# A change to a kernel

A Trainium2 kernel in raw Bass. Each change is traced through the code before it is run; then its result is given, and at the end why.

## The inputs

From the reference program:

~~~python
D_MODEL = 2048
BATCH = 1
SEQ = 512
DEPTH = 1
DEC_BATCH = 8
DEC_SEQ = 8
PAST_LEN = 2048
PAGE_SIZE = 128
MIX_WIDTH = D_MODEL
ATTN_WIDTH = MIX_WIDTH // 2
CONV_DIM = MIX_WIDTH - ATTN_WIDTH
HEAD_DIM = 64
N_HEADS = ATTN_WIDTH // HEAD_DIM
KV_HEADS = 4
Q_PER_KV = N_HEADS // KV_HEADS
KV_WIDTH = KV_HEADS * HEAD_DIM
N_BRANCH = 3
BLOCK = 64
N_SEL = 16
WINDOW = 512
CONV_W = 3
D_FF = 4 * D_MODEL
ALPHA = (2.0 * DEPTH) ** 0.25
BETA = (8.0 * DEPTH) ** -0.25
LN_EPS = 1e-5
Q_BLOCK = 32
NEG = -1e30
FORCED_SCORE = 1e9
PROJ_SPLITS = (ATTN_WIDTH, 2 * KV_WIDTH, 2 * KV_WIDTH, 2 * KV_WIDTH, N_HEADS * N_BRANCH, CONV_DIM, CONV_DIM, CONV_DIM)
PROJ_WIDTH = sum(PROJ_SPLITS)
kernel_name = 'nsa_shortconv_hymba_deepnorm_step'
_drawn_inputs = setup_inputs
def setup_inputs(seed: int = 0) -> dict:
    key = jax.random.key(seed)
    ks = jax.random.split(key, 20)
    nrm = jax.random.normal
    f32 = jnp.float32
    n_pages = PAST_LEN // PAGE_SIZE
    n_pool = (DEC_BATCH * n_pages * 5) // 4
    win_buf = min(WINDOW, PAST_LEN)
    page_table = jax.random.permutation(ks[6], n_pool)[:DEC_BATCH * n_pages].reshape(DEC_BATCH, n_pages).astype(jnp.int32)
    return {
        'x_prompt': nrm(ks[0], (BATCH, SEQ, D_MODEL), f32),
        'x_sample': nrm(ks[1], (DEC_BATCH, DEC_SEQ, D_MODEL), f32),
        'cache_cmp': nrm(ks[2], (DEPTH, n_pool, PAGE_SIZE, 2, KV_HEADS, HEAD_DIM), f32),
        'cache_slc': nrm(ks[3], (DEPTH, n_pool, PAGE_SIZE, 2, KV_HEADS, HEAD_DIM), f32),
        'cache_win': nrm(ks[4], (DEPTH, DEC_BATCH, win_buf, 2, KV_HEADS, HEAD_DIM), f32),
        'state_conv': nrm(ks[5], (DEPTH, DEC_BATCH, CONV_W - 1, CONV_DIM), f32),
        'page_table': page_table,
        'w_in': nrm(ks[7], (DEPTH, D_MODEL, PROJ_WIDTH), f32) * D_MODEL ** -0.5,
        'w_cmp_k': (1.0 + 0.1 * nrm(ks[8], (DEPTH, BLOCK, HEAD_DIM), f32)) / BLOCK,
        'w_cmp_v': (1.0 + 0.1 * nrm(ks[9], (DEPTH, BLOCK, HEAD_DIM), f32)) / BLOCK,
        'conv_w': nrm(ks[10], (DEPTH, CONV_W, CONV_DIM), f32) * CONV_W ** -0.5,
        'w_out': nrm(ks[11], (DEPTH, MIX_WIDTH, D_MODEL), f32) * (MIX_WIDTH ** -0.5 * BETA),
        'ln1_g': 1.0 + 0.02 * nrm(ks[12], (DEPTH, D_MODEL), f32),
        'ln1_b': 0.02 * nrm(ks[13], (DEPTH, D_MODEL), f32),
        'w_mlp1': nrm(ks[14], (DEPTH, D_MODEL, D_FF), f32) * D_MODEL ** -0.5,
        'w_mlp2': nrm(ks[15], (DEPTH, D_FF, D_MODEL), f32) * (D_FF ** -0.5 * BETA),
        'ln2_g': 1.0 + 0.02 * nrm(ks[16], (DEPTH, D_MODEL), f32),
        'ln2_b': 0.02 * nrm(ks[17], (DEPTH, D_MODEL), f32),
    }
def setup_inputs(seed=0):
    import zlib
    import numpy as np
    out = dict(_drawn_inputs(seed))
    spreads = {}
    factors = {'cache_cmp': 6.808,
     'cache_slc': 5.639,
     'w_cmp_k': 8.0,
     'w_cmp_v': 8.0,
     'ln1_g': 2.784,
     'ln1_b': 2.677,
     'ln2_g': 2.906,
     'ln2_b': 2.826}
    for name, (base, spread) in spreads.items():
        noise = np.random.default_rng([zlib.crc32(name.encode()), seed]).standard_normal(out[name].shape)
        drawn = base * np.exp(spread * noise) if base else spread * noise
        out[name] = jnp.asarray(drawn.astype(out[name].dtype))
    for name, factor in factors.items():
        out[name] = (out[name] * factor).astype(out[name].dtype)
    return out
~~~

## The kernel

This version passes the check below. Parts that the changes do not touch are left out, as marked.

~~~python
from contextlib import ExitStack
import numpy as np
import concourse.bass as bass
from concourse import mybir
ALU = mybir.AluOpType
ACT = mybir.ActivationFunctionType
AX = mybir.AxisListType
F32 = mybir.dt.float32
F32R = mybir.dt.float32r
I32 = mybir.dt.int32
U32 = mybir.dt.uint32
P = 128
D = 2048
TP = 512
NB, TS = 8, 8
TN = NB * TS
T = TP + TN
TH = T // 2
PAGE, NPAGE = 128, 16
PAST = PAGE * NPAGE
WIN = 512
HD = 64
G, R = 4, 4
BLK = 64
NBLK = PAST // BLK
PBLK = TP // BLK
NSEL = 16
FORCED = 3
CONV = 1024
# ... lines 30 to 32 left out
SCALE = HD ** -0.5
ALPHA = 2.0 ** 0.25
KT = D // P
PT_TOK = TP // P
C_Q, C_KV, C_G, C_XIN = 0, 1024, 2560, 2608
C_BG, C_CG = C_XIN + CONV, C_XIN + 2 * CONV
NG = 3 * G * R
NKV = 12
KV_CMP, KV_SLC, KV_WIN = 0, 4, 8
NCONV = CONV // P
S_GATE = 0
S_CONV = 1
S_Q = S_CONV + 3 * NCONV
S_KV = S_Q + 8
S_OUT = S_KV + NKV
# ... lines 48 to 60 left out
XU = 4 * (PT_TOK + 1)
UNITS = PT_TOK * G * R
ROWW = 2 * G * HD
class Names:
    pass
class Chain:
    def __init__(self, eng, sem):
        self.eng, self.sem, self.n, self.loop = eng, sem, 0, 0
    def __call__(self, ins):
        ins.then_inc(self.sem, 1)
        self.n += 1
        return self
    def wait(self):
        self.eng.wait_ge(self.sem, self.loop + self.n)
    def turns(self, count, per_turn):
        start, outer = self.n, self.loop
        with self.eng.Fori(0, count) as i:
# ... lines 78 to 85 left out
def build(nc, x_prompt, x_sample, cache_cmp, cache_slc, cache_win, state_conv, page_table, w_in, w_cmp_k,
          w_cmp_v, conv_w, w_out, ln1_g, ln1_b, w_mlp1, w_mlp2, ln2_g, ln2_b,
# ... lines 88 to 90 left out
    with ctx:
        def sem(name):
            return ctx.enter_context(nc.semaphore(name))
        base = -(-nc.sbuf_base // 64) * 64
        W0 = base
        A0 = W0 + 6 * 8192
        B0 = A0 + 2 * KT * T * 4
        C0 = B0 + (8 + NKV) * T * 4
        K0 = C0 + KT * T * 4
        fixed = [K0]
        def at(name, offset, shape, dt=F32):
            return nc.alloc_sbuf_tensor_at(name, shape, dt, offset=offset)
# ... lines 103 to 110 left out
        x_hi = at("x_hi", A0, [P, KT, T], F32R)
        x_lo = at("x_lo", A0 + KT * T * 4, [P, KT, T], F32R)
        x_rows = at("x_rows", B0, [P, PT_TOK + 1, D])
        gath = [at(f"gath{i}", B0 + 16384 * i, [P, GROW, ROWW]) for i in range(2)]
        wcmp = at("wcmp", B0 + 32768, [P, 2, GROW, HD])
        part = [at(f"part{i}", B0 + 36864 + 2048 * i, [P, ROWW]) for i in range(2)]
        q_t = at("q_t", B0, [P, R, 2, T])
        kv_t = at("kv_t", B0 + 8 * T * 4, [P, NKV, T])
        x_t = at("x_t", C0, [P, KT, T])
        mix = at("mix", C0, [P, KT, T])
        xin = at("xin", C0, [P, T])
        ZW = 2 + TP + NB * (2 + TS)
        zpad = at("zpad", C0 + 2304, [P, ZW])
        fir = at("fir", C0 + 4736, [P, ZW])
        cmp_t0 = at("cmp_t0", C0 + 7168, [P, NB, 4, NBLK])
        gates0 = at("gates0", C0 + 11264, [P, T])
        st_in = at("st_in", A0, [2 * NB, CONV])
        zl_rows = at("zl_rows", C0, [2 + 2 * NB, CONV])
        kvn = at("kvn", W0, [P, PT_TOK + 1, NKV * P])
        qbd = at("qbd", W0 + 30720, [P, NB, 2, P])
        cmp_t = at("cmp_t", W0 + 38912, [P, NB, 4, NBLK])
        causal = at("causal", W0 + 43008, [P, 2 * TP - P])
        same = at("same", W0 + 46592, [P, P])
        tok_of = at("tok_of", W0 + 47104, [P, TS])
        grp_of = at("grp_of", W0 + 47136, [P, G])
        pair_of = at("pair_of", W0 + 47168, [P, 2 * R * 2])
        before = at("before", W0 + 47232, [P, TS])
# ... lines 138 to 142 left out
        kn = at("kn", W0 + 51264, [P, 2, 2, TN])
# ... lines 144 to 146 left out
        gtmp = at("gtmp", X0 + 2048, [P, 3, TN])
        tmp = at("tmp", C0 + 13568, [P, 2, PBLK, BLK])
# ... lines 149 to 151 left out
        vcn = at("vcn", X0 + 12032, [PBLK, G * HD])
        vbd = at("vbd", X0 + 14080, [P, 2 * R, P])
# ... lines 154 to 173 left out
        assert X0 + 65536 <= B0
        wb = [at(f"wb{i}", W0 + 8192 * (1 - i), [P, WIN // P, ROWW]) for i in range(2)]
        sS = [at("sS0", W0 + 16384, [P, NS_COLS]), at("sS1", B0, [P, NS_COLS])]
        vn = [at(f"vn{i}", B0 + 10304 + 2048 * i, [TS, 2, G * HD]) for i in range(2)]
        kT = [at(f"kT{i}", B0 + 14400 + 4096 * i, [P, 2, 512]) for i in range(2)]
        NPB = 22
        sT = at("sT", B0 + 22592, [P, NPB, P])
        sq_ = [at(f"qb{i}", B0 + 33856 + 1024 * i, [P, 2, P]) for i in range(2)]
        sst = [at(f"sst{i}", B0 + 35904 + 64 * i, [P, 3, 2]) for i in range(2)]
        smx = [at(f"smx{i}", B0 + 36032 + 64 * i, [P, 8]) for i in range(2)]
        mix_hi = at("mix_hi", A0, [P, KT, T], F32R)
        mix_lo = at("mix_lo", A0 + KT * T * 4, [P, KT, T], F32R)
        h_hi = at("h_hi", A0, [P, KT, T], F32R)
        h_lo = at("h_lo", A0 + KT * T * 4, [P, KT, T], F32R)
        x_r = at("x_r", B0, [P, KT, T])
        h_t = at("h_t", C0, [P, KT, T])
        f_hi = at("f_hi", B0, [P, CT, T], F32R)
        f_lo = at("f_lo", B0 + CT * T * 4, [P, CT, T], F32R)
        Y0 = B0 + KT * T * 4
# ... lines 193 to 196 left out
        o_rows = [at(f"o_rows{i}", A0 + 8192 * i, [P, D]) for i in range(PT_TOK + 1)]
        ident = const("ident", [P, P])
        means = const("means", [P, P])
        sel8 = const("sel8", [P, P // GROW])
        pars = const("pars", [88, P])
        pars_t = const("pars_t", [P, 88])
        st_t = const("st_t", [P, NCONV, NB, 2])
        zlast = const("zlast", [P, NCONV, 2 + 2 * NB])
        pt_i = const("pt_i", [NPAGE // 2, 2 * NB], I32)
        pt_f = const("pt_f", [NPAGE // 2, 2 * NB])
        w_of = const("w_of", [NPAGE // 2, 1])
        spread = const("spread", [NPAGE // 2, P])
        p_of = const("p_of", [P, 1])
        idx = const("idx", [P, NGATH], U32)
        idx1 = [const(f"idx1{i}", [P, 1], U32) for i in range(4)]
        h_sum = const("h_sum", [P, T])
        w_rows = at("w_rows", A0 + 4096, [BLK, 4 * HD])
        wt = const("wt", [P, 2, BLK])
        LN1G, LN1B, LN2G, LN2B, CW = 0, KT, 2 * KT, 3 * KT, 4 * KT
        ps = ctx.enter_context(nc.psum_tensor("ps", [P, 8, 512], F32))
        def banks(a, n, cols):
            return ps[:, a:a + n, 0:cols]
        def flat(a, cols, rows=P):
            return ps[0:rows, a:a + 2, :].rearrange("p b c -> p (b c)")[:, 0:cols]
        x_dram = nc.dram_tensor("x_scratch", [P, KT * T], F32).ap()
        cmp_rows = cache_cmp.rearrange("o n (s j) c g d -> (o n s) (j c g d)", j=GROW)
        slc_rows = cache_slc.rearrange("o n (s j) c g d -> (o n s) (j c g d)", j=GROW)
        w_in_v = w_in[0].rearrange("(kt p) n -> p kt n", p=P)
        w_q_v = w_in[0][:, C_Q:C_Q + 1024].rearrange("(kt p) (a gl r d) -> p kt a gl r d", p=P, a=2, gl=2, r=R)
        s_par = sem("s_par")
# ... lines 227 to 242 stand in the diff
        s_q, s_qk, s_mx, s_ex, s_sc, s_pt_, s_pe, s_pv, s_of = (sem(n) for n in
            ("s_q", "s_qk", "s_mx", "s_ex", "s_sc", "s_ptr", "s_pe", "s_pv", "s_of"))
        s_sg = [sem(f"s_sg{i}") for i in range(4)]
# ... lines 246 to 258 stand in the diff
            rows = gath[v][:, :, m * G * HD:(m + 1) * G * HD].rearrange("p j (g d) -> p j g d", g=G)
# ... lines 260 to 273 stand in the diff
                for dst, src in halves:
                    sp.dma_start(dst, src).then_inc(s_w[s % 2], 16)
            def by_k(s, src):
                _, kt, n = src.shape
                dst = w_raw[s % 2][:, :].rearrange("p (k n) -> p k n", n=n)
                return [(dst[:, h:h + kt // 2, :], src[:, h:h + kt // 2, :]) for h in (0, kt // 2)]
            def q_halves(s, a, r):
                dst = w_raw[s % 2][:, :].rearrange("p (k gl n) -> p k gl n", gl=2, n=HD)
                return [(dst[:, :, gl, :], w_q_v[:, :, a, gl, r, :]) for gl in range(2)]
            def conv_cols(u, c):
                return w_in_v[:, :, bass.ds((C_XIN, C_CG, C_BG)[u] + c * P, P)]
            load(S_GATE, by_k(0, w_in_v[:, :, C_G:C_G + P]))
# ... lines 286 to 291 stand in the diff
                sp.dma_start(wcmp[:, m, :, :].rearrange("p j d -> p (j d)"),
# ... lines 293 to 299 stand in the diff
            with sp.Fori(1, NCONV // 2) as i:
                for u in range(6):
                    load(S_CONV + u, by_k(S_CONV + u, conv_cols(u % 3, 2 * i + u // 3)), it=6 * i)
            with sp.Fori(0, R) as r:
                for a in range(2):
                    load(S_Q + a, q_halves(S_Q + a, a, r), it=2 * r)
            with sp.Fori(0, NKV // 2) as i:
                for u in range(2):
                    load(S_KV + u, by_k(S_KV + u, w_in_v[:, :, bass.ds(C_KV + u * P + i * (2 * P), P)]), it=2 * i)
            sp.wait_ge(s_zlv, 1)
            sp.dma_start(new_conv_prompt.rearrange("o b j n -> (o b j) n"), zl_rows[0:2, :]).then_inc(s_zout, 16)
            sp.dma_start(new_conv_sample.rearrange("o b j n -> (o b j) n"), zl_rows[2:2 + 2 * NB, :]).then_inc(s_zout, 16)
# ... lines 312 to 317 left out
            for m, out in ((KV_CMP, new_cmp_sample), (KV_SLC, new_slc_sample)):
                sp.dma_start(out[0].rearrange("b t c g d -> (b t) (c g d)"), kvn[0:TN, PT_TOK, m * P:m * P + ROWW]).then_inc(s_kvout, 16)
            sp.dma_start(new_win_sample[0].rearrange("b t c g d -> b t (c g d)")[:, WIN - TS:WIN, :],
                         kvn[0:TN, PT_TOK, KV_WIN * P:KV_WIN * P + ROWW]).then_inc(s_kvout, 16)
# ... lines 322 to 329 left out
            sp.wait_ge(s_of, 2 * R + 2)
# ... lines 331 to 336 left out
            with sp.Fori(0, NB // 2) as i:
                for h in range(2):
                    load_window(h, i)
            w_att_v = w_out[0][0:CONV, :].rearrange("(a gl r d) n -> a gl d r n", a=2, gl=2, r=R)
            w_cnv_v = w_out[0][CONV:2 * CONV, :].rearrange("(k p) n -> p k n", p=P)
            def out_loads(s, i, u):
                n = bass.ds(i * (2 * P) + u * P, P)
                dst = w_raw[s % 2]
                loads = [(dst[gl * HD:(gl + 1) * HD, 0:CONV].rearrange("p (r a n) -> p r a n", r=R, a=2)[:, :, a, :],
                          w_att_v[a, gl][:, :, n]) for a in range(2) for gl in range(2)]
                return loads + [(dst[:, CONV:2 * CONV].rearrange("p (k n) -> p k n", n=P), w_cnv_v[:, :, n])]
# ... lines 348 to 351 left out
            sp.dma_start(x_r[:, :, :].rearrange("p k t -> p (k t)"), x_dram).then_inc(s_xr, 16)
            with sp.Fori(1, KT // 2) as i:
# ... lines 354 to 357 left out
            with sp.Fori(0, NCHUNK) as c:
                with sp.Fori(0, CT // 2) as i:
                    for u in range(2):
                        load(S_MLP + u, by_k(S_MLP + u, w1_v[:, :, bass.ds(c * CHUNK + i * (2 * P) + u * P, P)]), it=16 * c + 2 * i)
                with sp.Fori(0, CT // 2) as i:
# ... lines 363 to 366 left out
            for n in range(XU):
                q, t = n // (PT_TOK + 1), n % (PT_TOK + 1)
                cols = slice(q * 512, (q + 1) * 512)
                sp.wait_ge(o_cp[n % 2], n // 2 + 1)
                if t < PT_TOK:
                    sp.dma_start(y_prompt[0, t * P:(t + 1) * P, cols], o_rows[t][:, cols]).then_inc(s_out, 16)
                else:
                    sp.dma_start(y_sample.rearrange("b t d -> (b t) d")[:, cols], o_rows[t][0:TN, cols]).then_inc(s_out, 16)
            sp.wait_ge(s_out, 16 * (1 + XU))
            sp.wait_ge(s_zout, 32)
        @block.gpsimd
        def _(pool):
            pc = Chain(pool, s_pool)
            pc(nc.gpsimd.memset(ident[:, :], 0.0))
# ... lines 381 to 384 left out
            pc(nc.gpsimd.affine_select(out=ident[:, :], in_=ident[:, :], compare_op=ALU.not_equal, fill=1.0,
# ... lines 386 to 401 left out
            pool.wait_ge(s_tr, XU)
# ... lines 403 to 413 left out
            def cmp_v(i, v):
                pool.wait_ge(s_gath[v], 16 + 16 * i)
                times_cmp(nc.gpsimd, v, 1).then_inc(s_vmul, 1)
            cmp_gather(0, 0)
            with pool.Fori(0, NGATH // 2 - 1) as i:
# ... lines 419 to 424 left out
            pool.wait_ge(s_acc, 2 + S_Q)
# ... lines 426 to 432 left out
            for br in range(3):
                pc(nc.gpsimd.affine_select(out=gexp[:, br, :].rearrange("c (h t) -> c h t", t=TS),
                                           in_=gexp[:, br, :].rearrange("c (h t) -> c h t", t=TS),
                                           compare_op=ALU.not_equal, fill=1.0, base=-br,
                                           pattern=[[-3, G * R], [0, TS]], channel_multiplier=1))
            pc(nc.gpsimd.affine_select(out=cbias[:, :, :], in_=cbias[:, :, :], compare_op=ALU.is_ge, fill=NEG,
                                       base=1 - BLK, pattern=[[P, PT_TOK], [-BLK, PBLK]], channel_multiplier=1))
# ... lines 440 to 470 left out
            pool.wait_ge(s_of, 2 + 2 * R)
# ... lines 472 to 474 left out
            with pool.Fori(1, NB // 2) as i:
# ... lines 476 to 478 left out
        def split_hi(act, s, pairs=0):
            act.wait_ge(s_w[s % 2], raw_in(s, pairs))
            act.wait_ge(s_gemm, s + 1 + 2 * pairs)
            nc.scalar.activation(w_hi[s % 2][:, :], w_raw[s % 2][:, :], ACT.Copy).then_inc(s_hi, 1)
        def split_lo(dve, s, pairs=0):
            dve.wait_ge(s_hi, s + 1 + 2 * pairs)
            nc.vector.tensor_tensor(w_lo[s % 2][:, :], w_raw[s % 2][:, :], w_hi[s % 2][:, :].bitcast(F32),
                                    ALU.subtract).then_inc(s_lo, 1)
        def acc(s):
            return banks(2 * (s % 2), 2, TH)
        def y_copy(eng, n):
            q, t = n // (PT_TOK + 1), n % (PT_TOK + 1)
            rows = P if t < PT_TOK else TN
            eng.wait_ge(o_tr, n + 1)
            dst, src = o_rows[t][0:rows, q * 512:(q + 1) * 512], ps[0:rows, n % 8, :]
            if n % 2:
                nc.scalar.activation(dst, src, ACT.Copy).then_inc(o_cp[1], 1)
            else:
                nc.vector.tensor_copy(dst, src).then_inc(o_cp[0], 1)
        @block.scalar
        def _(act):
            split_hi(act, S_GATE)
            def x_parts_act(t, n, q):
# ... lines 502 to 508 stand in the diff
                    x_parts_act(t, P, q)
            for q in range(4):
                x_parts_act(PT_TOK, TN, q)
            split_hi(act, S_CONV)
            act.wait_ge(s_gate, 1)
            nc.scalar.activation(gates0[0:NG, :], gates0[0:NG, :], ACT.Sigmoid).then_inc(s_gate, 1)
            with act.Fori(0, (S_OUT - 2) // 2) as i:
# ... lines 516 to 518 left out
            for t in range(PT_TOK + 1):
                n = P if t < PT_TOK else TN
                act.wait_ge(s_kvT, t + 1)
                nc.scalar.activation(kvn[0:n, t, :].rearrange("p (b c) -> p b c", b=3), ps[0:n, 3 * (t % 2):3 * (t % 2) + 3, :], ACT.Copy).then_inc(s_kvn, 1)
# ... lines 523 to 527 left out
            nc.scalar.activation(pct[:, :], ps[:, 0, :], ACT.Copy).then_inc(s_a, 1)
            act.wait_ge(s_one, 9)
            nc.scalar.activation(pcts[:, :, :].rearrange("p b n -> p (b n)"), flat(5, NB * P, NBLK), ACT.Copy).then_inc(s_a, 1)
            act.wait_ge(s_one, 10)
            nc.scalar.activation(vcs[:, :, :, :].rearrange("p (c b) a n -> p c (b a n)", c=4), ps[0:NBLK, 0:4, :], ACT.Copy).then_inc(s_a, 1)
            act.wait_ge(s_zout, 32)
            for j in range(2 * R):
                act.wait_ge(s_one, 11 + j)
                nc.scalar.activation(mix[:, j, 0:TP], ps[:, j % 4, :], ACT.Copy).then_inc(s_a, 1)
# ... lines 537 to 543 left out
            def p_q(a, r):
                nc.scalar.activation(pq[a][:, :], q_t[:, bass.ds(r, 1), a, 0:TP].rearrange("p r t -> p (r t)"), ACT.Copy, scale=SCALE).then_inc(s_q, 1)
            def p_act(r, last):
                for u in range(16):
# ... lines 548 to 550 left out
                    nc.scalar.activation(pT[u % 2][:, 0:2 * nk, :].rearrange("p x q -> p (x q)"), flat(4, 2 * nk * P), ACT.Copy).then_inc(s_pe, 1)
# ... lines 552 to 562 left out
            with act.Fori(0, R - 1) as r:
                p_act(r, False)
            p_act(R - 1, True)
            def k_copy(h, i, c):
# ... lines 567 to 569 left out
                nc.scalar.activation(kT[kp][:, :, :], banks(2 * kp, 2, 512), ACT.Copy).then_inc(t_ke, 1)
# ... lines 571 to 576 left out
            def p_copy(h, i, g):
# ... lines 578 to 580 left out
                if g < 5:
                    nc.scalar.activation(sT[:, 4 * g:4 * g + 4, :].rearrange("p x q -> p (x q)"), ps[:, bank, :], ACT.Copy).then_inc(t_pe, 1)
                else:
                    nc.scalar.activation(sT[0:TS, 20:22, :].rearrange("p x q -> p (x q)"), ps[0:TS, bank, 0:2 * P], ACT.Copy).then_inc(t_pe, 1)
# ... lines 585 to 600 left out
            with act.Fori(0, NB // 2 - 1) as i:
# ... lines 602 to 606 left out
            with act.Fori(0, KT // 2) as i:
                for v in range(2):
                    k = bass.ds(2 * i + v, 1)
                    nc.scalar.activation(mix_hi[:, k, :], mix[:, k, :], ACT.Copy).then_inc(s_mhi, 1)
            split_hi(act, S_OUT + 1)
            with act.Fori(0, KT // 2 - 1) as i:
# ... lines 613 to 616 left out
            def norm_act(turn, b0, split):
                with act.Fori(0, KT // 2) as i:
# ... lines 619 to 624 left out
                with act.Fori(0, KT // 2) as i:
# ... lines 626 to 632 left out
            norm_act(0, LN1B, True)
            def hidden_act(s, v, c, i):
# ... lines 635 to 638 left out
                nc.scalar.activation(f_hi[:, bass.ds(2 * i + v, 1), :], fs[v][:, :], ACT.Copy).then_inc(f_h, 1)
            def chunk_act(c, last):
                with act.Fori(0, CT // 2) as i:
# ... lines 642 to 644 left out
                with act.Fori(0, CT // 2 - last) as i:
                    for u in range(2):
                        split_hi(act, S_MLP + CT + u + 2, 8 * c + i)
            with act.Fori(0, NCHUNK - 1) as c:
                chunk_act(c, 0)
            chunk_act(NCHUNK - 1, 1)
            norm_act(1, LN2B, False)
            for n in range(1, XU, 2):
                y_copy(act, n)
        @block.vector
        def _(dve):
            dc = Chain(dve, s_dve)
# ... lines 657 to 662 stand in the diff
            dc.wait()
            nc.vector.tensor_scalar(pt_f[:, :], pt_f[:, :], w_of[:, 0:1], None, ALU.subtract).then_inc(s_pt, 1)
            dve.wait_ge(s_pre, 1)
            nc.vector.tensor_scalar(idx[:, :], ps[:, 4, 0:NGATH], 16.0, p_of[:, 0:1], ALU.mult, ALU.add).then_inc(s_idx, 1)
            dve.wait_ge(s_pre, 2)
# ... lines 668 to 685 stand in the diff
                return [(a[:, 0, :], 0), (a[:, 1, 0:TP - TH], TH), (a[:, 1, TP - TH:TH], TP)]
            def done(s, it=0):
                dve.wait_ge(s_gemm, s + 3 + it)
            dve.wait_ge(s_xsave, 16)
            dve.wait_ge(s_xlo, XU)
            dc(nc.vector.memset(zpad[:, 0:2], 0.0))
            done(S_GATE)
            nc.vector.tensor_copy(gates0[0:NG, :].rearrange("p (h t) -> p h t", h=2), acc(S_GATE)[0:NG, :, :]).then_inc(s_gate, 1)
            dve.wait_ge(s_gate, 1)
# ... lines 695 to 704 left out
            def conv_z(s, it, c):
                done(s, it)
                for src, t0 in pieces(s):
                    if t0 < TP:
                        dc(nc.vector.tensor_tensor(zpad[:, 2 + t0:2 + t0 + src.shape[1]], src, xin[:, t0:t0 + src.shape[1]], ALU.mult))
                    else:
                        dc(nc.vector.tensor_tensor(sample(zpad, 2, TS), src.rearrange("p (b t) -> p b t", b=NB),
# ... lines 712 to 717 left out
                taps = [pars_t[:, bass.ds(CW + j * NCONV + c, 1)] for j in range(3)]
# ... lines 719 to 722 left out
            def conv_y(s, it, c):
                done(s, it)
                dc.wait()
                out = mix[:, bass.ds(NCONV + c, 1), :].rearrange("p c t -> p (c t)")
                for src, t0 in pieces(s):
                    if t0 < TP:
                        dc(nc.vector.tensor_tensor(out[:, t0:t0 + src.shape[1]], src, fir[:, t0:t0 + src.shape[1]], ALU.mult))
                    else:
                        dc(nc.vector.tensor_tensor(out[:, TP:T].rearrange("p (b t) -> p b t", b=NB),
                                                   src.rearrange("p (b t) -> p b t", b=NB), fir_sample(), ALU.mult))
                dc.wait()
                dve.sem_inc(s_acc, 1)
            def compress(i, v):
# ... lines 736 to 739 left out
                dve.wait_ge(s_vmul, v + 1 + 4 * i)
# ... lines 741 to 749 left out
            split_lo(dve, S_CONV + 1)
            for i in dc.turns(NCONV // 2, 30):
                for u in range(6):
# ... lines 753 to 759 left out
                    split_lo(dve, s + 2, 3 * i)
                    if u in (0, 1, 3, 4):
                        compress(i, (0, 1, None, 2, 3)[u])
                    if u == 3:
                        keep_cmp(i, 0)
                    if u == 5:
                        keep_cmp(i, 1)
# ... lines 767 to 778 stand in the diff
                    split_lo(dve, S_KV + u + 2, i)
            for m in range(2):
                keep_pair(m)
                dve.wait_ge(s_acc, 2 + S_KV + 2 * m + 2)
                rows = kv_t[:, KV_CMP + 2 * m:KV_CMP + 2 * m + 2, 0:TP].rearrange("p a (n l) -> p a n l", l=BLK)
                dc(nc.vector.tensor_tensor(tmp[:, :, :, :], rows, wt[:, m, :].unsqueeze(1).unsqueeze(1).broadcast_to([P, 2, PBLK, BLK]), ALU.mult))
# ... lines 785 to 787 left out
            with dve.Fori(2, NKV // 2 - 1) as i:
                keep_pair(i)
            keep(kv_t[:, NKV - 2, :], S_KV + NKV - 2, 0)
            keep(kv_t[:, NKV - 1, :], S_KV + NKV - 1, 0)
            dc(nc.vector.memset(qbd[:, :, :, :], 0.0))
            dve.wait_ge(s_mask, 1)
            dc(nc.vector.tensor_reduce(tok_of[:, :], ident[:, :].rearrange("p (x t) -> p t x", t=TS), AX.X, ALU.add))
            dc(nc.vector.tensor_reduce(grp_of[:, :], ident[:, :].rearrange("p (g x) -> p g x", g=G), AX.X, ALU.add))
            dc(nc.vector.tensor_reduce(pair_of[:, :], ident[:, :].rearrange("p (j n) -> p j n", n=PBLK), AX.X, ALU.add))
            dc(nc.vector.tensor_reduce(before[:, :], tri[:, :, :].rearrange("p x t -> p t x"), AX.X, ALU.add))
            dc(nc.vector.tensor_copy(e8[:, :].rearrange("n (x m) -> n x m", m=PBLK),
                                     ident[0:PBLK, 0:PBLK].unsqueeze(1).broadcast_to([PBLK, P // PBLK, PBLK])))
            dc.wait()
            for g in range(G):
                dc(nc.vector.tensor_scalar(same[:, g * 32:(g + 1) * 32].rearrange("p (r t) -> p r t", r=R),
                                           tok_of[:, :].unsqueeze(1).broadcast_to([P, R, TS]), grp_of[:, g:g + 1], None, ALU.mult))
            for m in range(2):
                dc(nc.vector.tensor_scalar(nmask[:, m, :], before[:, :], NEG, None, ALU.mult))
            for gl in range(2):
                half = slice(gl * HD, (gl + 1) * HD)
                dc(nc.vector.tensor_copy(kbd[half, :, gl * PBLK:(gl + 1) * PBLK], kc[half, 0:2, :]))
                for a in range(2):
                    g = 2 * a + gl
                    dc(nc.vector.tensor_scalar(qbd[half, :, a, g * 32:(g + 1) * 32].rearrange("p b (r t) -> p b r t", r=R),
# ... lines 812 to 819 left out
            dc(nc.vector.tensor_tensor(gtmp[:, :, :].rearrange("p m (b t) -> p (m b) t", t=TS),
                                       ps[:, 7, 0:3 * TN].rearrange("p (x t) -> p x t", t=TS),
# ... lines 822 to 829 left out
            nc.vector.tensor_copy(vcn[:, :], ps[0:PBLK, 0, 0:G * HD]).then_inc(s_b, 1)
# ... lines 831 to 841 left out
            nc.vector.tensor_tensor(heads, heads, st1[:, :].unsqueeze(2).broadcast_to([P, PT_TOK * 16, PBLK]), ALU.subtract).then_inc(s_b, 1)
# ... lines 843 to 847 left out
            nc.vector.tensor_tensor(ss[:, :, :], seqs, st3[:, :].unsqueeze(2).broadcast_to([P, NB, NBLK]), ALU.subtract).then_inc(s_b, 1)
            dve.wait_ge(s_one, 6)
            for a in range(2):
                last = nc.vector.tensor_tensor(
                    vbd[:, a:2 * R:2, :].rearrange("p r (g d) -> p r g d", g=2),
                    ps[:, 3, a * P:(a + 1) * P].rearrange("p (g d) -> p g d", g=2).unsqueeze(1).broadcast_to([P, R, 2, HD]),
                    pair_of[:, :].rearrange("p (r a g) -> p a r g", a=2, g=2)[:, a].unsqueeze(3).broadcast_to([P, R, 2, HD]), ALU.mult)
# ... lines 855 to 862 left out
            for i in range(PT_TOK):
                dc(nc.vector.tensor_tensor(st1[:, i * 16:(i + 1) * 16].rearrange("p (r a g) -> p r a g", r=R, a=2),
                                           st2[:, i * 16:(i + 1) * 16].rearrange("p (r a g) -> p r a g", r=R, a=2),
                                           gn[:, i, :].rearrange("p (a g r m) -> p m r a g", a=2, g=2, r=R)[:, 0], ALU.mult))
# ... lines 867 to 886 left out
            each(lambda b, row: nc.vector.max(m8[:, b, :], row))
            each(lambda b, row: nc.vector.match_replace(row, m8[:, b, :], row, -2.0))
            each(lambda b, row: nc.vector.max(m5[:, b, :], row))
            dc(nc.vector.memset(m5[:, :, NSEL - FORCED - 8:8], -1.0))
            dc.wait()
            each(lambda b, row: nc.vector.match_replace(row, m5[:, b, :], row, -2.0))
# ... lines 893 to 897 left out
            outs = flat(4, NB * P).rearrange("p (b a g x) -> p b a g x", b=NB, a=2, g=2)
            for gl in range(2):
                for a in range(2):
                    half = slice(gl * HD, (gl + 1) * HD)
                    dc(nc.vector.tensor_copy(mix[half, a:2 * R:2, TP:T].rearrange("p r (b t) -> p b r t", b=NB),
                                             outs[half, :, a, gl, :].rearrange("p b (r t) -> p b r t", r=R)))
            dve.wait_ge(s_a, 5 + 2 * R)
# ... lines 905 to 984 left out
            def s_out_add(h, i):
                dve.wait_ge(t_pv, 12 + 6 * h + 6 + 12 * i)
                for gl in range(2):
                    half = slice(gl * HD, (gl + 1) * HD)
                    tile = mix[half, 0:2 * R, bass.ds(16 * i + TP + TS * h, TS)].rearrange("p (r a) t -> p a r t", a=2)
                    last = nc.vector.tensor_tensor(
                        tile, tile, ps[half, 6, 0:P].rearrange("p (a g r t) -> p g a r t", a=2, g=2, r=R)[:, gl], ALU.add)
                last.then_inc(t_of, 1)
            def dve_phase(k, p, place=None):
# ... lines 994 to 1004 left out
                if place == "last P":
                    split_lo(dve, S_OUT)
# ... lines 1007 to 1017 left out
            with dve.Fori(0, KT // 2) as i:
                for v in range(2):
                    k = bass.ds(2 * i + v, 1)
                    dve.wait_ge(s_mhi, v + 1 + 2 * i)
                    nc.vector.tensor_tensor(mix_lo[:, k, :], mix[:, k, :], mix_hi[:, k, :].bitcast(F32), ALU.subtract).then_inc(s_mlo, 1)
            split_lo(dve, S_OUT + 1)
            dve.wait_ge(s_xr, 16)
# ... lines 1025 to 1038 left out
            dve.wait_ge(s_mlo, KT)
            with dve.Fori(0, KT // 2) as i:
                for u in range(2):
                    residual(S_OUT + u, i, u)
                    add_up(S_OUT + u, 2 * i, 0, 2 * i + u)
                    split_lo(dve, S_OUT + u + 2, i)
            def norm_dve(turn, g0, split):
                dve.wait_ge(l_mean, turn + 1)
                with dve.Fori(0, KT // 2) as i:
                    for v in range(2):
                        k = bass.ds(2 * i + v, 1)
                        view = h_t[:, k, :].rearrange("p k (h t) -> p (k h) t", h=2)
                        nc.vector.tensor_tensor(view, view, banks(4, 2, TH), ALU.subtract).then_inc(l_sub, 1)
# ... lines 1052 to 1059 left out
                def low(k):
                    dve.wait_ge(l_aff, k + 1)
                    tile = bass.ds(k, 1)
                    nc.vector.tensor_tensor(h_lo[:, tile, :], h_t[:, tile, :], h_hi[:, tile, :].bitcast(F32), ALU.subtract).then_inc(l_lo, 1)
                scale(0)
                scale(1)
                with dve.Fori(0, KT // 2 - 1) as i:
# ... lines 1067 to 1073 left out
            norm_dve(0, LN1G, True)
            dve.sem_inc(f_f, 2)
            def hidden_dve(s, v, c, i):
# ... lines 1077 to 1083 left out
                nc.vector.tensor_tensor(f_lo[:, bass.ds(2 * i + v, 1), :].rearrange("p k t -> p (k t)"), fs[v][:, :],
                                        f_hi[:, bass.ds(2 * i + v, 1), :].rearrange("p k t -> p (k t)").bitcast(F32), ALU.subtract).then_inc(f_l, 1)
# ... lines 1086 to 1096 left out
            def chunk_dve(c, first=False, last=False):
                with dve.Fori(0, CT // 2) as i:
                    for u in range(2):
                        hidden_dve(S_MLP + u, u, c, i)
                        split_lo(dve, S_MLP + u + 2, 8 * c + i)
                if last:
                    clear_sum(1)
                with dve.Fori(0, CT // 2 - last) as i:
                    for u in range(2):
                        add_out(c, i, u, first)
                        split_lo(dve, S_MLP + CT + u + 2, 8 * c + i)
# ... lines 1108 to 1117 left out
            with dve.Fori(1, NCHUNK - 1) as c:
                chunk_dve(c)
            chunk_dve(NCHUNK - 1, last=True)
            norm_dve(1, LN2G, False)
            for n in range(0, XU, 2):
                y_copy(dve, n)
        @block.tensor
        def _(pe):
# ... lines 1126 to 1131 stand in the diff
            nc.tensor.transpose(ps[:, 5, 0:88], pars[:, :], ident[0:88, 0:88])
            for c in range(NCONV):
                last = nc.tensor.transpose(ps[:, 6, c * 16:(c + 1) * 16], st_in[:, c * P:(c + 1) * P], ident[0:2 * NB, 0:2 * NB])
# ... lines 1135 to 1149 stand in the diff
                hi, lo = w_hi[s % 2], w_lo[s % 2]
                a_hi, a_lo = acts
                for j in range(tiles):
                    out = banks(2 * (s % 2) + 4 * j, 2, TH)
                    for k in range(kts):
                        if ready is not None and j == 0:
                            pe.wait_ge(ready, before + k + 1)
                        at_ = (k * tiles + j) * n
                        for m, (w, x) in enumerate(((hi, a_hi), (hi, a_lo), (lo, a_hi))):
                            for h in range(2):
                                last = nc.tensor.matmul(out[:, h, :], w[:, at_:at_ + n], x[:, k, h * TH:(h + 1) * TH],
                                                        start=(k == 0 and m == 0), stop=(k == kts - 1 and m == 2))
                last.then_inc(s_gemm, 1)
            pe.wait_ge(s_xlo, XU)
            x_parts = (x_hi, x_lo)
            gemm(S_GATE, 0, x_parts)
# ... lines 1166 to 1170 left out
                    o = m * NBLK + (v % 2) * (NBLK // 2)
                    last = nc.tensor.matmul(ps[:, 4 + v // 2, o:o + NBLK // 2], part[v % 2][:, m * P:(m + 1) * P],
                                            sel8[:, :], start=True, stop=True)
                last.then_inc(s_sel, 1)
            with pe.Fori(0, NCONV // 2) as i:
                for u in range(6):
# ... lines 1177 to 1189 stand in the diff
                n = P if t < PT_TOK else TN
                if t >= 2:
                    pe.wait_ge(s_kvn, t - 1)
                for m in range(NKV):
                    last = nc.tensor.transpose(ps[0:n, 3 * (t % 2) + m // 4, (m % 4) * P:(m % 4 + 1) * P],
                                               kv_t[:, m, t * P:t * P + n], ident[:, :])
                last.then_inc(s_kvT, 1)
            pe.wait_ge(s_gate, 2)
            for t in range(PT_TOK):
                last = nc.tensor.transpose(ps[:, 6, t * NG:(t + 1) * NG], gates0[0:NG, t * P:(t + 1) * P], ident[0:NG, 0:NG])
            last.then_inc(s_one, 1)
            pe.wait_ge(s_mask, 1)
            for m in range(3):
                last = nc.tensor.matmul(ps[:, 7, m * TN:(m + 1) * TN], gexp[:, m, :], gates0[0:NG, TP:T], start=True, stop=True)
# ... lines 1204 to 1206 left out
            for a in range(2):
                last = nc.tensor.transpose(ps[0:PBLK, 0, a * P:(a + 1) * P], kc[:, 2 + a, :], ident[:, :])
            last.then_inc(s_one, 1)
            for i in range(PT_TOK):
                for r in range(R):
# ... lines 1212 to 1221 left out
            nc.tensor.matmul(ps[:, 3, 0:G * HD], e8[:, :], vcn[:, :], start=True, stop=True).then_inc(s_one, 1)
            pe.wait_ge(s_b, 6)
            for i in range(PT_TOK):
                last = nc.tensor.transpose(ps[:, 0, i * P:(i + 1) * P], sc[:, i, :], ident[:, :])
# ... lines 1226 to 1229 left out
            for b in range(NB):
                last = nc.tensor.transpose(flat(5, NB * P, NBLK)[:, b * P:(b + 1) * P], pg[:, b, :], ident[:, :])
            last.then_inc(s_one, 1)
            pe.wait_ge(s_a, 3)
            for b in range(NB):
                for a in range(2):
                    m = 2 * b + a
                    last = nc.tensor.transpose(ps[0:NBLK, m // 4, (m % 4) * P:(m % 4 + 1) * P], cmp_t[:, b, 2 + a, :], ident[:, :])
            last.then_inc(s_one, 1)
            for j in range(2 * R):
# ... lines 1240 to 1242 left out
            for b in range(NB):
                for a in range(2):
                    o = (2 * b + a) * HD
                    last = nc.tensor.matmul(flat(4, NB * P)[:, o:o + HD], vcs[:, b, a, :], pcts[:, b, a * HD:(a + 1) * HD], start=True, stop=True)
            last.then_inc(s_one, 1)
            def p_qk(u, r):
                a, gl, n = u // 8 % 2, UNIT_HEAD[u % 8], (UNIT_TILE[u % 8] + 1) * P
                half = slice(gl * HD, (gl + 1) * HD)
# ... lines 1251 to 1256 left out
            def p_turn(u, r):
# ... lines 1258 to 1260 left out
                for x in range(2 * nk):
                    br, kt = x // nk, x % nk
                    last = nc.tensor.transpose(ps[:, 4 + x // 4, (x % 4) * P:(x % 4 + 1) * P], pS[u % 4][:, br, kt * P:(kt + 1) * P], ident[:, :])
                last.then_inc(s_pt_, 1)
            def p_pv(u, r):
# ... lines 1266 to 1270 left out
                for x in range(2 * nk):
                    br, kt = x // nk, x % nk
                    v0 = ((KV_SLC, KV_WIN)[br] + 2 + a) * P + gl * HD
                    last = nc.tensor.matmul(ps[gl * HD:(gl + 1) * HD, 6 + a, i * P:(i + 1) * P], kvn[:, kt, v0:v0 + HD], pT[u % 2][:, x, :],
# ... lines 1275 to 1292 left out
            with pe.Fori(0, R - 1) as r:
                p_pe(r, False)
            p_pe(R - 1, True)
            def k_turn(h, i, c):
# ... lines 1297 to 1302 left out
                for a in range(2):
                    for j in range(4):
                        src = sg[2 * h + c // 2][:, 4 * (c % 2) + j, a * P:(a + 1) * P] if c < 4 else wb[h][:, j, a * P:(a + 1) * P]
                        last = nc.tensor.transpose(ps[:, 2 * kp + a, j * P:(j + 1) * P], src, ident[:, :])
# ... lines 1307 to 1333 left out
            def s_pvs(h, i, g):
# ... lines 1335 to 1339 left out
                for x in range(4 if g < 5 else 2):
                    for a in range(2):
                        cols = slice(G * HD + a * P, G * HD + (a + 1) * P)
# ... lines 1343 to 1435 left out
~~~

## The check

Each version is built for the chip and then run in the instruction-level simulator with its race detector on. The run must end, and the outputs must be finite and agree with the reference within bounds. A version can fail by a data race, a semaphore race, a deadlock, NaN or inf, wrong values, a read of memory that it has not written, or a refusal by the build. The simulator fills memory that was never written with NaN and refuses most reads of bytes that still belong to an earlier tile.

## Change 1, to the kernel above

~~~diff
--- before.py
+++ after.py
@@ -227,16 +227,15 @@
         s_x = [sem(f"s_x{t}") for t in range(PT_TOK + 1)]
         s_asked, s_wcmp, s_pt, s_idx = sem("s_asked"), sem("s_wcmp"), sem("s_pt"), sem("s_idx")
         s_const = sem("s_const")
-        s_idxs = sem("s_idxs")
         s_w = [sem(f"s_w{i}") for i in range(2)]
         s_hi, s_lo, s_gemm, s_acc = sem("s_hi"), sem("s_lo"), sem("s_gemm"), sem("s_acc")
-        s_tr, s_trv = sem("s_tr"), sem("s_trv")
-        s_pre, s_prev = sem("s_pre"), sem("s_prev")
+        s_tr = sem("s_tr")
+        s_pre = sem("s_pre")
         s_xt, s_xhi, s_xlo, s_xsave = sem("s_xt"), sem("s_xhi"), sem("s_xlo"), sem("s_xsave")
         s_gath = [sem(f"s_gath{i}") for i in range(2)]
         s_idx1, s_gfree, s_part, s_sel, s_cmpv = sem("s_idx1"), sem("s_gfree"), sem("s_part"), sem("s_sel"), sem("s_cmpv")
-        s_gate, s_vmul = sem("s_gate"), sem("s_vmul")
-        s_wr, s_wcopy = sem("s_wr"), sem("s_wcopy")
+        s_gate, s_vmul, s_xtd = sem("s_gate"), sem("s_vmul"), sem("s_xtd")
+        s_wr = sem("s_wr")
         s_kvT, s_kvn, s_kvout = sem("s_kvT"), sem("s_kvn"), sem("s_kvout")
         s_one, s_b, s_a = sem("s_one"), sem("s_b"), sem("s_a")
         s_mask = sem("s_mask")
@@ -246,13 +245,13 @@
         s_wb, s_vn = [sem(f"s_wb{i}") for i in range(2)], [sem(f"s_vn{i}") for i in range(2)]
         t_i, t_qb, t_kt, t_ke, t_qk, t_se, t_mx, t_ex, t_sc, t_pt, t_pe, t_pv, t_of = (sem(n) for n in
             ("t_i", "t_qb", "t_kt", "t_ke", "t_qk", "t_se", "t_mx", "t_ex", "t_sc", "t_pt", "t_pe", "t_pv", "t_of"))
-        s_mhi, s_mlo, s_xr, s_res = sem("s_mhi"), sem("s_mlo"), sem("s_xr"), sem("s_res")
+        s_mhi, s_mlo, s_xr = sem("s_mhi"), sem("s_mlo"), sem("s_xr")
         l_mean, l_sub, l_sq, l_acc, l_eps, l_sd, l_mul, l_aff, l_hi, l_lo = (sem(n) for n in
             ("l_mean", "l_sub", "l_sq", "l_acc", "l_eps", "l_sd", "l_mul", "l_aff", "l_hi", "l_lo"))
         l_sum = sem("l_sum")
         f_rl, f_f, f_h, f_l = sem("f_rl"), sem("f_f"), sem("f_h"), sem("f_l")
         o_tr, o_cp = sem("o_tr"), [sem(f"o_cp{i}") for i in range(2)]
-        s_dve, s_act, s_pool = sem("s_dve"), sem("s_act"), sem("s_pool")
+        s_dve, s_pool = sem("s_dve"), sem("s_pool")
         s_zlT, s_zlv, s_zout, s_out = sem("s_zlT"), sem("s_zlv"), sem("s_zout"), sem("s_out")
         block = ctx.enter_context(nc.Block())
         def times_cmp(eng, v, m):
@@ -260,14 +259,6 @@
             return eng.tensor_tensor(rows, rows, wcmp[:, m, :, :].unsqueeze(2).broadcast_to([P, GROW, G, HD]), ALU.mult)
         @block.sync
         def _(sp):
-            for row, ap in ((LN1G, ln1_g), (LN1B, ln1_b), (LN2G, ln2_g), (LN2B, ln2_b)):
-                sp.dma_start(pars[row:row + KT, :], ap.rearrange("o (k p) -> (o k) p", p=P)).then_inc(s_par, 16)
-            sp.dma_start(pars[CW:CW + 3 * NCONV, :], conv_w.rearrange("o j (c p) -> (o j c) p", p=P)).then_inc(s_par, 16)
-            sp.dma_start(st_in[:, :], state_conv.rearrange("o b j n -> (o b j) n")).then_inc(s_par, 16)
-            sp.dma_start(pt_i[:, :], page_table.rearrange("b (h w) -> w (b h)", w=NPAGE // 2),
-                         allow_slow_non_contiguous=True).then_inc(s_par, 16)
-            for m in range(4):
-                sp.dma_start(w_rows[:, m * HD:(m + 1) * HD], (w_cmp_k, w_cmp_v)[m // 2][0]).then_inc(s_wr, 16)
             def load(s, halves, it=0):
                 if s >= 2 or not isinstance(it, int):
                     sp.wait_ge(s_lo, s - 1 + it)
@@ -286,6 +277,14 @@
             for t in range(PT_TOK):
                 sp.dma_start(x_rows[:, t, :], x_prompt[0, t * P:(t + 1) * P, :]).then_inc(s_x[t], 16)
             sp.dma_start(x_rows[0:TN, PT_TOK, :], x_sample.rearrange("b t d -> (b t) d")).then_inc(s_x[PT_TOK], 16)
+            for row, ap in ((LN1G, ln1_g), (LN1B, ln1_b), (LN2G, ln2_g), (LN2B, ln2_b)):
+                sp.dma_start(pars[row:row + KT, :], ap.rearrange("o (k p) -> (o k) p", p=P)).then_inc(s_par, 16)
+            sp.dma_start(pars[CW:CW + 3 * NCONV, :], conv_w.rearrange("o j (c p) -> (o j c) p", p=P)).then_inc(s_par, 16)
+            sp.dma_start(st_in[:, :], state_conv.rearrange("o b j n -> (o b j) n")).then_inc(s_par, 16)
+            sp.dma_start(pt_i[:, :], page_table.rearrange("b (h w) -> w (b h)", w=NPAGE // 2),
+                         allow_slow_non_contiguous=True).then_inc(s_par, 16)
+            for m in range(4):
+                sp.dma_start(w_rows[:, m * HD:(m + 1) * HD], (w_cmp_k, w_cmp_v)[m // 2][0]).then_inc(s_wr, 16)
             load(S_CONV, by_k(1, conv_cols(0, 0)))
             sp.wait_ge(s_tr, XU)
             for m, wc in enumerate((w_cmp_k, w_cmp_v)):
@@ -293,7 +292,8 @@
                              wc[0].rearrange("(s j) d -> s (j d)", s=GROW).unsqueeze(0).broadcast_to([P // GROW, GROW, GROW * HD])
                              ).then_inc(s_wcmp, 16)
             load(S_CONV + 1, by_k(S_CONV + 1, conv_cols(1, 0)))
-            sp.wait_ge(s_xt, XU)
+            sp.wait_ge(s_xt, 3 * (PT_TOK + 1))
+            sp.wait_ge(s_xtd, PT_TOK + 1)
             sp.dma_start(x_dram, x_t[:, :, :].rearrange("p k t -> p (k t)")).then_inc(s_xsave, 16)
             for u in range(2, 6):
                 load(S_CONV + u, by_k(S_CONV + u, conv_cols(u % 3, u // 3)))
@@ -502,7 +502,8 @@
                 act.wait_ge(s_tr, 4 * t + q + 1)
                 src = ps[:, q, :].rearrange("p (k c) -> p k c", c=P)[:, :, 0:n]
                 cols = bass.ds(t * P, n)
-                nc.scalar.activation(x_t[:, 4 * q:4 * q + 4, cols], src, ACT.Copy).then_inc(s_xt, 1)
+                if q < 3:
+                    nc.scalar.activation(x_t[:, 4 * q:4 * q + 4, cols], src, ACT.Copy).then_inc(s_xt, 1)
                 nc.scalar.activation(x_hi[:, 4 * q:4 * q + 4, cols], src, ACT.Copy).then_inc(s_xhi, 1)
             with act.Fori(0, PT_TOK) as t:
                 for q in range(4):
@@ -657,6 +658,20 @@
             dve.sem_inc(s_acc, 2)
             dve.sem_inc(s_gfree, 2)
             dve.sem_inc(s_cmpv, 2)
+            split_lo(dve, S_GATE)
+            def x_lo_part(t, n, q):
+                src = ps[:, q, :].rearrange("p (k c) -> p k c", c=P)[:, :, 0:n]
+                cols = bass.ds(t * P, n)
+                dve.wait_ge(s_xhi, 4 * t + q + 1)
+                if q == 3:
+                    nc.vector.tensor_copy(x_t[:, 4 * q:4 * q + 4, cols], src).then_inc(s_xtd, 1)
+                nc.vector.tensor_tensor(x_lo[:, 4 * q:4 * q + 4, cols], src,
+                                        x_hi[:, 4 * q:4 * q + 4, cols].bitcast(F32), ALU.subtract).then_inc(s_xlo, 1)
+            with dve.Fori(0, PT_TOK) as t:
+                for q in range(4):
+                    x_lo_part(t, P, q)
+            for q in range(4):
+                x_lo_part(PT_TOK, TN, q)
             dve.wait_ge(s_par, 7 * 16)
             dve.wait_ge(s_const, 1)
             dc(nc.vector.tensor_copy(pt_f[:, :], pt_i[:, :]))
@@ -668,18 +683,6 @@
             dc(nc.vector.tensor_copy(pars_t[:, :], ps[:, 5, 0:88]))
             dc(nc.vector.tensor_copy(st_t[:, :, :, :].rearrange("p c b j -> p (c b j)"), ps[:, 6, 0:P]))
             dc(nc.vector.tensor_copy(wt[:, :, :].rearrange("p m l -> p (m l)"), ps[:, 7, 0:2 * BLK]))
-            split_lo(dve, S_GATE)
-            def x_lo_part(t, n, q):
-                dve.wait_ge(s_xhi, 4 * t + q + 1)
-                src = ps[:, q, :].rearrange("p (k c) -> p k c", c=P)[:, :, 0:n]
-                cols = bass.ds(t * P, n)
-                nc.vector.tensor_tensor(x_lo[:, 4 * q:4 * q + 4, cols], src,
-                                        x_hi[:, 4 * q:4 * q + 4, cols].bitcast(F32), ALU.subtract).then_inc(s_xlo, 1)
-            with dve.Fori(0, PT_TOK) as t:
-                for q in range(4):
-                    x_lo_part(t, P, q)
-            for q in range(4):
-                x_lo_part(PT_TOK, TN, q)
             split_lo(dve, S_CONV)
             def pieces(s):
                 a = acc(s)
@@ -767,12 +770,12 @@
             def keep(dst, s, it):
                 done(s, it)
                 nc.vector.tensor_copy(dst.rearrange("p (h t) -> p h t", h=2), acc(s)).then_inc(s_acc, 1)
-            dve.wait_ge(s_zlT, 1)
-            nc.vector.tensor_copy(zl_rows[:, :], flat(4, CONV, 2 + 2 * NB)).then_inc(s_zlv, 1)
             with dve.Fori(0, R) as r:
                 for a in range(2):
                     keep(q_t[:, bass.ds(r, 1), a, :].rearrange("p r t -> p (r t)"), S_Q + a, 2 * r)
                     split_lo(dve, S_Q + a + 2, r)
+            dve.wait_ge(s_zlT, 1)
+            nc.vector.tensor_copy(zl_rows[:, :], flat(4, CONV, 2 + 2 * NB)).then_inc(s_zlv, 1)
             def keep_pair(i):
                 for u in range(2):
                     keep(kv_t[:, bass.ds(2 * i + u, 1), :].rearrange("p r t -> p (r t)"), S_KV + u, 2 * i)
@@ -1126,6 +1129,15 @@
             pe.sem_inc(s_gemm, 2)
             pe.sem_inc(s_sel, 2)
             pe.wait_ge(s_const, 1)
+            for t in range(PT_TOK + 1):
+                n = P if t < PT_TOK else TN
+                pe.wait_ge(s_x[t], 16)
+                for q in range(4):
+                    if t:
+                        pe.wait_ge(s_xlo, 4 * (t - 1) + q + 1)
+                    for k in range(4):
+                        last = nc.tensor.transpose(ps[:, q, k * P:k * P + n], x_rows[0:n, t, (4 * q + k) * P:(4 * q + k + 1) * P], ident[0:n, 0:n])
+                    last.then_inc(s_tr, 1)
             pe.wait_ge(s_pt, 1)
             pe.wait_ge(s_wr, 64)
             nc.tensor.matmul(ps[:, 4, 0:NGATH], spread[:, :], pt_f[:, :], start=True, stop=True).then_inc(s_pre, 1)
@@ -1135,15 +1147,6 @@
             for m in range(2):
                 last = nc.tensor.transpose(ps[:, 7, m * BLK:(m + 1) * BLK], w_rows[:, m * P:(m + 1) * P], ident[0:BLK, 0:BLK])
             last.then_inc(s_pre, 1)
-            for t in range(PT_TOK + 1):
-                n = P if t < PT_TOK else TN
-                pe.wait_ge(s_x[t], 16)
-                for q in range(4):
-                    if t:
-                        pe.wait_ge(s_xlo, 4 * (t - 1) + q + 1)
-                    for k in range(4):
-                        last = nc.tensor.transpose(ps[:, q, k * P:k * P + n], x_rows[0:n, t, (4 * q + k) * P:(4 * q + k + 1) * P], ident[0:n, 0:n])
-                    last.then_inc(s_tr, 1)
             def gemm(s, it, acts, kts=KT, tiles=1, n=P, ready=None, before=0):
                 pe.wait_ge(s_lo, s + 1 + it)
                 pe.wait_ge(s_acc, s + 1 + it)
@@ -1177,13 +1180,16 @@
                     gemm(S_CONV + u, 6 * i, x_parts)
                     if u in (1, 2, 4, 5):
                         sum_blocks(i, (None, 0, 1, None, 2, 3)[u])
+            with pe.Fori(0, R) as i:
+                for u in range(2):
+                    gemm(S_Q + u, 2 * i, x_parts)
             pe.wait_ge(s_cmpv, 2 + NB)
             for c in range(NCONV):
                 last = nc.tensor.transpose(flat(4, CONV, 2 + 2 * NB)[:, c * P:(c + 1) * P], zlast[:, c, :], ident[:, :])
             last.then_inc(s_zlT, 1)
-            with pe.Fori(0, (8 + NKV) // 2) as i:
+            with pe.Fori(0, NKV // 2) as i:
                 for u in range(2):
-                    gemm(S_Q + u, 2 * i, x_parts)
+                    gemm(S_KV + u, 2 * i, x_parts)
             pe.wait_ge(s_acc, 2 + S_OUT)
             pe.wait_ge(s_zlv, 1)
             for t in range(PT_TOK + 1):
~~~

### Trace

1. Hunks in the diff's order.
   - Semaphores: `s_idxs`, `s_trv`, `s_prev`, `s_wcopy`, `s_res`, `s_act` go; `s_xtd` is new.
   - SP: the loads of `pars`, `st_in`, `pt_i`, `w_rows` (`s_par` 7 × 16 in total, `s_wr` 4 × 16) move behind the `S_GATE` weight load and the `x_rows` loads.
   - SP: the wait before the `x_dram` store becomes `s_xt` 15 plus `s_xtd` 5.
   - ACT: `x_t` is copied only for q < 3.
   - DVE: `split_lo(S_GATE)` and the `x_lo` loop move ahead of the `s_par` wait; q = 3 gains an `x_t` copy from bank 3.
   - DVE: the `zl_rows` copy moves after the Q keeps.
   - PE: the x transposes (banks 0 to 3) move ahead of the small preparation work (banks 4 to 7).
   - PE: the Q and KV gemms become two loops with the `zlast` transposes (banks 4 and 5) between them.

2. Semaphores. No printed line uses a removed name. Some regions are left out, so the printed lines show only that no visible use remains. `s_xtd` is incremented by DVE alone and waited on by SP alone.

3. Counts for `x_t`. There are 5 tiles (4 in the loop plus the sample tile). ACT gives `s_xt` 3 per tile, so 15 = `3 * (PT_TOK + 1)`. DVE gives `s_xtd` one per tile, so 5. Both waits can be met only when every copy has completed, so the save to `x_dram` reads complete data.

4. Does the DVE copy of bank 3 collide with ACT or PE? `x_lo_part` waits `s_xhi >= 4 * t + q + 1`, the increment on ACT's last read of that bank for that tile. For t=0, q=3 the value is 4; for t=2, q=3 it is 12; for the sample tile it is 20. PE rewrites bank q for tile t only after `s_xlo >= 4 * (t - 1) + q + 1`, which is on the subtract that follows the copy. The Trainium skill (PSUM page) calls VectorE's queue strict FIFO, and both instructions read the same bank on that engine before the increment. The two writes, `x_t` and `x_lo`, go to different areas. Closed by the `s_xlo` wait. Operands are legal: a VectorE read of one fp32 PSUM tensor into SBUF.

5. Is there a cycle in the new start-up order? PE needs `s_const`, `s_x[t]` and `s_xlo`. DVE needs `s_hi` for `split_lo(S_GATE)`, then `s_xhi`. ACT needs `s_w[0]`, `s_gemm >= 1` (PE has already done `sem_inc(s_gemm, 2)`), then `s_tr`. SP issues the gate weights, x and small loads without waiting on any of these. After the 20 parts, DVE reaches `s_par >= 112`, makes `pt_f` and raises `s_pt`; PE, past its x loop, takes `s_pt`. No printed cycle appears.

6. The moved small loads: who else owns their bytes? `pars`, `pt_i` are `const` tensors. The other two are not:
   `st_in = at("st_in", A0, [2 * NB, CONV])` covers partitions 0 to 15, bytes A0+0 to A0+4095.
   `w_rows = at("w_rows", A0 + 4096, [BLK, 4 * HD])` covers partitions 0 to 63, bytes A0+4096 to A0+5119.
   `x_hi = at("x_hi", A0, [P, KT, T], F32R)` has a k row of 576 × 4 = 2304 bytes. So `st_in` overlies all of k=0 and the first 1792 bytes of k=1. `w_rows` overlies the end of k=1 (from 4096 to 4607) and the first 512 bytes of k=2, that is token columns 0 to 127 of k=2.

7. What kept those lifetimes apart before the change? PE transposed `st_in` into bank 6 and `w_rows` into bank 7 first, after waits for the loads, and only then did the x transposes that raise `s_tr`. ACT's first `x_hi` write waits `s_tr >= 1`. Transposes on PE complete in program order, so the first x transpose finishing implied that the reads of `st_in` and `w_rows` were over, and the reads in turn followed the loads.

8. What orders them after the change? ACT at t=0, q=0 waits `s_tr >= 1` and writes `x_hi[:, 0:4, 0:128]`: partitions 0 to 127, offsets 0 to 511, 2304 to 2815, 4608 to 5119 and 6912 to 7423. `s_tr` = 1 now needs only `s_const` and `s_x[0]`. SP issues `sp.dma_start(st_in[:, :], ...)` with no wait at all, behind the five x loads. Its completion raises `s_par`. Is `s_par` or `s_wr` waited on by ACT before `x_hi`? `split_hi(S_GATE)` waits `s_w[0]` and `s_gemm`; `x_parts_act` waits `s_tr`. PE's x loop waits `s_x[t]`, `s_const`, `s_xlo`. DVE's `dve.wait_ge(s_par, 7 * 16)` now stands after all 20 `x_lo` parts. PE's `pe.wait_ge(s_wr, 64)` stands after its x loop. No printed edge joins the DMA write of `st_in` with the ACT writes of the same bytes.
   The x loads being ahead on the SP queue does not help either: the DMA page of the Trainium skill says completion is not FIFO per issuing engine and the ordering a kernel author has after a DMA is its completion semaphore. Even queue order would put the `st_in` write after the x load, which is just when ACT begins to write.

9. Does the damage also exist in a fixed schedule? If the DMA lands late, partitions 0 to 15 of `x_hi` for k=0 and most of k=1 hold convolution state, and DVE may subtract either version. If it lands early, ACT replaces `st_in`, and PE's later `nc.tensor.transpose(ps[:, 6, ...], st_in[...])` reads split x values into `st_t`. `w_rows` likewise, at offsets 4608 to 5119 and more columns in later trips. So one consumer is wrong whichever way the race falls, with finite values. The unordered pair is met before any output exists.

10. `zl_rows` and the split gemm loops. Q runs 4 × 2 gemms from `S_Q` = 25, KV runs 6 × 2 from `S_KV` = 33; 20 in all, as before, with the same bank parity. PE's transposes use banks 4 and 5 while the gemms use 0 to 3. DVE does the 8 Q keeps, then waits `s_zlT`, which PE raises after the 8 Q gemms; the first two KV weights' `split_lo` come from the last Q trip (`S_Q + a + 2` with r = 3). SP's `s_zlv` wait follows its KV loads, whose later `s_lo` values DVE supplies in the KV keeps. No cycle shows here.

11. Weighing. The counts, bank handoff and loop split close. The fault is the `st_in`/`w_rows` alias with `x_hi` at A0: the SP loads and ACT's writes have no ordering on any schedule, and the race detector is expected to report this pair early. Wrong values would be the consequence behind it. Forecast: a data race in SBUF between the `st_in` or `w_rows` DMA and the `x_hi` activation.

Verdict before the run: it fails with a data race (chance of passing: 3 in 100).

### Result

The version failed with a data race.

~~~text
RaceCondition: Single-core race (core 0)
WRITE(x_hi_55) without proper synchronization with prior op WRITE(st_in_72) that updates s_par to 96, but this WRITE only waited on s_par >= 0. The prior op is SDMA packets on HWDGE queue of SP (qSPDynamicHW) engines 0,1,2,3,4,5,6,7,8,9,10,11,12,13,14,15 (#12 on engine 0).
Prior Instruction I-198 :  SP DMACopy out=[dt.float32@st_in_72_set:[[1024, 16], [1, 1024]]] in=[dt.float32@in_state_conv_set:[[1024, 16], [1, 1024]]] queue=qSPDynamicHW mode=Copy oob_is_err=True cce_op=AluOpType.bypass single_packet=False ant_dge_precooked=True  update:S[s_par]+=16
Current Instruction I-962 : ACT Activation out=[dt.float32r@x_hi_55_set:R[Activation_tmp_960][[9216, 128], [576, 4], [1, 128]]] in=[dt.float32@ps_set:[[4096, 128], [1, 512]], 0, 1, 0] func=ActivationFunctionType.Copy  update:S[s_xhi]++1
~~~

## Trying a fix

Step 8 names this pair: `WRITE(st_in_72)` is I-198, the SP load raising `s_par` to 96, and `WRITE(x_hi_55)` is I-962 on ACT, having waited only `s_par >= 0`. Both overlap at A0, as does `w_rows`; separate bytes preserve the new order.

~~~diff
--- before.py
+++ after.py
@@ -125,5 +125,5 @@
         cmp_t0 = at("cmp_t0", C0 + 7168, [P, NB, 4, NBLK])
         gates0 = at("gates0", C0 + 11264, [P, T])
-        st_in = at("st_in", A0, [2 * NB, CONV])
+        st_in = at("st_in", B0 + 40960, [2 * NB, CONV])
         zl_rows = at("zl_rows", C0, [2 + 2 * NB, CONV])
         kvn = at("kvn", W0, [P, PT_TOK + 1, NKV * P])
@@ -211,5 +211,5 @@
         idx1 = [const(f"idx1{i}", [P, 1], U32) for i in range(4)]
         h_sum = const("h_sum", [P, T])
-        w_rows = at("w_rows", A0 + 4096, [BLK, 4 * HD])
+        w_rows = at("w_rows", B0 + 45056, [BLK, 4 * HD])
         wt = const("wt", [P, 2, BLK])
         LN1G, LN1B, LN2G, LN2B, CW = 0, KT, 2 * KT, 3 * KT, 4 * KT
~~~

`x_rows` ends at B0 + 40960, as does `part[1]`. `st_in` takes 4096 bytes and `w_rows` 1024, ending at B0 + 46080, exactly C0. Only `kv_t` visibly shares these bytes, and its DVE writes wait for gemms that PE issues after the preparation transposes. Both `x_hi` overlaps disappear. The remaining risks are an early user of this gap in a left-out line and a second fault hidden by the first; a pass is likely. Chance of passing: 88 in 100.

The patched version passed the check.

The run confirms that the relocated `st_in` and `w_rows` pass together in the simulator; neither hunk was tested alone, and the patched version was not run on a chip. The patch cures the fault: the shared bytes are gone, with no wait added. It keeps the whole change and gives up no overlap, only the 5120 bytes below C0, which no printed tensor uses before `kv_t`. Putting PE's preparation work back before its x loop would not do alone: PE would wait for `s_pt`, which DVE now raises only after its `x_lo` loop, and that loop needs PE's x transposes, so the kernel would deadlock. DVE's preparation of `pt_f` would have to move back as well, which would undo part of the change.

## Why change 1 failed

The deciding rule, from the DMA page of the Trainium skill, is that the ordering a kernel author has after a DMA is its completion semaphore. Before the change PE supplied that order: it waited for the loads, read both buffers, and only then ran the x transposes that let ACT write.

A chip would be harmed too (not run): either `x_hi` takes state values, or PE transposes x values as `st_in`.

The trace in hindsight. The forecast was right. Steps 6 to 8 decided it and hold: the overlap at `A0`, the order PE once supplied, and its loss.

Step 2 could not exclude uses of the removed semaphores in left-out lines. The patched version builds and passes, which settles that doubt in the simulator, along with the bank 3 handoff of step 4, the start-up order of step 5 and the split loops of step 10. The `w_rows` half of the fault rests on the printed offsets and waits, since the message names only `st_in`. The patched version has neither half.

To carry over. When start-up loads or the work that consumes them move past a pipeline loop, compute the byte ranges of their buffers and check whether the old program order was the only thing separating them from a buffer that the loop writes.
